# A change to a kernel

A Trainium2 kernel in Tile. Each change is traced through the code before it is run; then its result is given, and at the end why.

## The inputs

From the reference program:

~~~python
D_MODEL = 1024
BATCH = 1
SEQ = 1024
DEPTH = 1
PLE_DIM = 256
ATTN_HEADS = 8
ATTN_KV_HEADS = 2
ATTN_HEAD_DIM = 64
ATTN_GROUPS = ATTN_HEADS // ATTN_KV_HEADS
WINDOW = 128
ATTN_BLOCK = 128
ROPE_THETA = 10000.0
DN_HEADS = 4
DN_HEAD_DIM = 128
DN_CONV = 4
DN_CHUNK = 64
D_FF = 4 * D_MODEL
EPS = 1e-6
ATTN_Q = ATTN_HEADS * ATTN_HEAD_DIM
ATTN_KV = ATTN_KV_HEADS * ATTN_HEAD_DIM
DN_W = DN_HEADS * DN_HEAD_DIM
MIX_WIDTH = ATTN_Q + DN_W
SPLIT_SIZES = (ATTN_Q, ATTN_KV, ATTN_KV, DN_W, DN_W, DN_W, DN_W, DN_HEADS, DN_HEADS)
D_IN = sum(SPLIT_SIZES)
CONV_CH = 3 * DN_W
D_MIX = D_MODEL
POOL_WINDOWS = (2, 4, 8, 16)
POOL_GROUPS = len(POOL_WINDOWS)
POOL_CH = 64
POOL_WIDTH = POOL_GROUPS * POOL_CH
MAX_WIN = max(POOL_WINDOWS)
HGRN_WIDTH = D_MIX - POOL_WIDTH
HGRN_HEAD_DIM = 128
HGRN_HEADS = HGRN_WIDTH // HGRN_HEAD_DIM
CHUNK = 64
D_FF_2 = 4 * D_MODEL
RMS_EPS = 1e-5
IN_WIDTH = POOL_WIDTH + 4 * HGRN_WIDTH
_drawn_inputs = setup_inputs
def setup_inputs(seed=0):
    out = dict(first_inputs(seed))
    for name, value in second_inputs(seed + 1).items():
        if name != "x":
            out[name + "_2"] = value
    return out
def setup_inputs(seed=0):
    import zlib
    import numpy as np
    out = dict(_drawn_inputs(seed))
    spreads = {}
    factors = {'norm_mix': 3.431,
     'dn_norm': 5.731,
     'sinks': 64.0,
     'norm_mlp': 8.507,
     'norm_ple': 200.0,
     'p': 6.068,
     'w_ple_gate': 8.0,
     'w_ple_proj': 6.09}
    for name, (base, spread) in spreads.items():
        noise = np.random.default_rng([zlib.crc32(name.encode()), seed]).standard_normal(out[name].shape)
        drawn = base * np.exp(spread * noise) if base else spread * noise
        out[name] = __import__('jax').numpy.asarray(drawn.astype(out[name].dtype))
    for name, factor in factors.items():
        out[name] = (out[name] * factor).astype(out[name].dtype)
    return out
~~~

## The kernel

This version passes the check below. Parts that the changes do not touch are left out, as marked.

~~~python
import numpy as np
from contextlib import ExitStack
import concourse.bass as bass
import concourse.tile as tile
from concourse import mybir
from concourse._compat import with_exitstack
F32 = mybir.dt.float32
F32R = mybir.dt.float32r
I32 = mybir.dt.int32
ACTF = mybir.ActivationFunctionType
ALU = mybir.AluOpType
AX = mybir.AxisListType
S = 1024
D = 1024
KD = D // 128
H = 512
NC = S // 128
COLS = {}
_n = 0
for _name, _w in [
    ("norm_mix", 8), ("norm_mlp", 8), ("norm_ple", 8), ("norm_final", 8), ("norm_mix_2", 8),
    ("norm_mlp_2", 8), ("final_2", 8), ("conv", 48), ("dn_norm", 1), ("hgrn_g", 6), ("lb", 6),
    ("pool_scale", 2), ("a_log", 4), ("dt_bias", 4), ("sinks", 8), ("pool_inv", 2),
# ... lines 24 to 28 left out
_n = 0
for _name, _w in [
    ("ident", 128), ("ones", 128), ("triu", 128), ("slow", 128), ("perm", 128), ("masks", 7 * 128),
    ("amask", 256), ("sel", 8), ("pool_first", 32),
]:
    CC[_name] = (_n, _n + _w)
    _n += _w
NCONST = _n
TAPS = None
@with_exitstack
def block_kernel(ctx: ExitStack, tc: tile.TileContext, A):
    nc = tc.nc
    V, SC, G, PE = nc.vector, nc.scalar, nc.gpsimd, nc.tensor
    const = ctx.enter_context(tc.tile_pool(name="const", bufs=1))
# ... lines 43 to 50 stand in the diff
    def tl(pool, tag, bufs, w=H, dt=F32):
        return pool.tile([128, w], dt, tag=tag, name=tag, bufs=bufs)
    def tt(tag):
        return tl(pt, tag, TBUFS[tag])
    def tu():
        return pu.tile([128, H], F32R, tag="u", name="u")
    def mmps():
        return psm.tile([128, H], F32, tag="m", name="m")
    def axps():
        return psx.tile([128, H], F32, tag="x", name="x")
    def sm(w, tag):
        return tl(pt, tag, 3, w)
    def tap(name, t):
        if TAPS is not None and name in TAPS:
            nc.sync.dma_start(out=TAPS[name], in_=t)
    smalls = const.tile([128, NSMALL], F32, name="smalls")
    nc.scalar.dma_start(out=smalls, in_=A["smalls"])
    consts = const.tile([128, NCONST], F32, name="consts")
    nc.scalar.dma_start(out=consts, in_=A["consts"])
    def small(name, i=0, n=1):
        a = COLS[name][0] + i
        return smalls[:, a:a + n]
    def cst(name):
        a, b = CC[name]
        return consts[:, a:b]
    ident, ones, triu, slow = cst("ident"), cst("ones"), cst("triu"), cst("slow")
    def mask(l):
        return cst("masks")[:, l * 128:(l + 1) * 128]
    def b4(ap, n=4):
        return ap.unsqueeze(1).to_broadcast([128, n, 128])
    def g4(t, n=4):
        return t.rearrange("p (a b) -> p a b", a=n)
    def col4(ap3):
        return ap3.to_broadcast([128, ap3.shape[1], 128])
    def hs(h):
        return slice(h * H, (h + 1) * H)
    def cs(c):
        return slice(c * 128, (c + 1) * 128)
    def split(src, hi, lo):
        SC.copy(hi, src)
        V.tensor_tensor(lo, src, hi.bitcast(F32), ALU.subtract)
    def load_w(src):
        raw = tl(pw, "wr", 2, 1024)
        nc.sync.dma_start(out=raw, in_=src)
        hi, lo = tl(pw, "wh", 3, 1024, F32R), tl(pw, "wl", 3, 1024, F32R)
        split(raw, hi, lo)
        return hi, lo
    def acc(ps, w, off, x):
        whi, wlo = w
        for k, (xh, xl) in enumerate(x):
            s = slice(off + k * 128, off + (k + 1) * 128)
# ... lines 102 to 104 left out
    def rsqrt(v, r, a):
        V.tensor_scalar(r.bitcast(I32), v.bitcast(I32), 1, None, ALU.arith_shift_right)
        V.tensor_scalar(r.bitcast(I32), r.bitcast(I32), -1.0, float(0x5F3759DF), ALU.mult, ALU.add)
        for _ in range(3):
            V.tensor_tensor(a, r, r, ALU.mult)
            V.scalar_tensor_tensor(a, v, -0.5, a, ALU.mult, ALU.mult)
            V.scalar_tensor_tensor(r, a, 1.5, r, ALU.add, ALU.mult)
        return r
    def rms(x, eps):
        a = tt("ac")
        SC.activation(a, x[0], ACTF.Square)
        for k in range(1, KD):
            sq = tt("sq")
            SC.activation(sq, x[k], ACTF.Square)
            V.tensor_tensor(a, a, sq, ALU.add)
        ps = axps()
        for c in range(4):
            PE.matmul(ps[:, c:c + 1], a[:, cs(c)], ones[:, 0:1], start=True, stop=True)
# ... lines 123 to 129 stand in the diff
        return ps
    def normed(x, gname, eps):
        r = rms(x, eps)
        u = []
        for k in range(KD):
            f = tt("f")
            V.scalar_tensor_tensor(f, x[k], small(gname, k), r, ALU.mult, ALU.mult)
            hi, lo = tu(), tu()
# ... lines 138 to 144 stand in the diff
                for j, w in enumerate(ws):
# ... lines 146 to 151 stand in the diff
        if direct:
            hi, lo = tu(), tu()
            split(f, hi, lo)
            mix["u"][h, i] = (hi, lo)
        else:
            nc.scalar.dma_start(out=mix["d"][cs(i), hs(h)], in_=f)
    def mix_in(mix, h):
        x = []
        for i in range(KD):
            if (h, i) not in mix["u"]:
                f = tt("f")
                nc.scalar.dma_start(out=f, in_=mix["d"][cs(i), hs(h)])
                hi, lo = tu(), tu()
                split(f, hi, lo)
# ... lines 166 to 175 stand in the diff
            V.tensor_tensor(v, v, row, ALU.mult)
        V.tensor_scalar(v, v, 1.0 / 128, eps, ALU.mult, ALU.add)
        rsqrt(v, r, a)
# ... lines 179 to 188 stand in the diff
    u = []
    with scope("x0") as px:
        for h in range(2):
            x = []
            for k in range(KD):
                t = tl(px, "x", 16)
                nc.sync.dma_start(out=t, in_=A["xT"][cs(k), hs(h)])
                x.append(t)
            u.append(normed(x, "norm_mix", 1e-6))
    e1 = ctx.enter_context(ExitStack())
    p1 = e1.enter_context(scope("p1"))
    rawba = const.tile([128, 64], F32, name="rawba")
    nc.scalar.dma_start(out=rawba, in_=A["w_ba"])
    wba = tl(pw, "wh", 3, 1024, F32R)
    V.memset(wba.bitcast(F32), 0.0)
    w3 = wba.rearrange("p (k c) -> p k c", k=KD)
    r3 = rawba.rearrange("p (k c) -> p k c", k=KD)
    SC.copy(w3[:, :, 0:8], r3)
    V.tensor_tensor(w3[:, :, 8:16], r3, w3[:, :, 0:8].bitcast(F32), ALU.subtract)
    baF = tl(p1, "y", 9)
    baT = axps()
    for h in range(2):
        ps = mmps()
        for k in range(KD):
            PE.matmul(ps, wba[:, cs(k)], u[h][k][0], start=(k == 0), stop=False)
            PE.matmul(ps, wba[:, cs(k)], u[h][k][1], start=False, stop=(k == KD - 1))
        SC.copy(baF[0:16, :], ps[0:16, :])
        for c in range(4):
            o = (4 * h + c) * 8
            PE.matmul(baT[:, o:o + 8], baF[0:16, cs(c)], cst("sel")[0:16, :], start=True, stop=True)
    ba = const.tile([128, 64], F32, name="ba")
    V.tensor_copy(ba, baT[:, 0:64])
    ba3 = ba.rearrange("p (c x) -> p c x", c=NC)
    def c3(name, w=32):
        t = const.tile([128, w], F32, name=name)
        return t, t.rearrange("p (c x) -> p c x", x=4)
    beta, beta3 = c3("beta")
    tmp, tmp3 = c3("tmp")
    SC.activation(beta3, ba3[:, :, 0:4], ACTF.Sigmoid)
    xa, xa3 = c3("xa")
    V.tensor_tensor(xa3, ba3[:, :, 4:8], small("dt_bias", 0, 4).unsqueeze(1).to_broadcast([128, NC, 4]), ALU.add)
    ea = const.tile([128, 4], F32, name="ea")
    SC.activation(ea, small("a_log", 0, 4), ACTF.Exp)
    SC.activation(tmp, xa, ACTF.Abs)
    SC.activation(tmp, tmp, ACTF.Exp, scale=-1.0)
    zz, _ = c3("zz")
    V.tensor_scalar(zz, tmp, 2.0, None, ALU.add)
    V.reciprocal(zz, zz)
    V.tensor_tensor(zz, zz, tmp, ALU.mult)
    z2, _ = c3("z2")
    V.tensor_tensor(z2, zz, zz, ALU.mult)
    V.tensor_scalar(tmp, z2, 1.0 / 17, 1.0 / 15, ALU.mult, ALU.add)
    for i in (13, 11, 9, 7, 5, 3, 1):
        V.tensor_tensor(tmp, tmp, z2, ALU.mult)
        V.tensor_scalar(tmp, tmp, 1.0 / i, None, ALU.add)
    V.scalar_tensor_tensor(tmp, tmp, 2.0, zz, ALU.mult, ALU.mult)
    V.scalar_tensor_tensor(tmp, xa, 0.0, tmp, ALU.max, ALU.add)
    gg, gg3 = c3("gg")
    V.tensor_tensor(gg3, tmp3, ea.unsqueeze(1).to_broadcast([128, NC, 4]), ALU.mult)
    V.tensor_scalar(gg, gg, -1.0, None, ALU.mult)
    ps = axps()
    PE.matmul(ps[:, 0:32], triu, gg, start=True, stop=True)
    PE.matmul(ps[:, 32:64], slow, gg, start=True, stop=True)
    PE.matmul(ps[:, 64:96], ones, gg, start=True, stop=True)
    dec, dec3 = c3("dec", 96)
    SC.activation(dec, ps[:, 0:96], ACTF.Exp)
    eG3, ekd3, dl3 = dec3[:, 0:8], dec3[:, 8:16], dec3[:, 16:24]
    neg, neg3 = c3("neg")
    V.tensor_scalar(neg, dec[:, 0:32], -1.0, None, ALU.mult)
    tap("gg", gg)
    tap("beta", beta)
    def attn_in(pool):
        cosT, sinT = tl(pool, "cos", 1, S), tl(pool, "sin", 1, S)
        nc.scalar.dma_start(out=cosT, in_=A["cos"])
        nc.scalar.dma_start(out=sinT, in_=A["sin"])
# ... lines 264 to 329 stand in the diff
        y = []
        z = tl(p1, "z", 4)
        def ev(i, h, ps):
            if i == 3:
                SC.activation(z, ps, ACTF.Sigmoid)
                V.tensor_tensor(z, ps, z, ALU.mult)
                return
            x = tl(p1, "x", 4, H + 3)
            tail = tails[:, (j * 3 + i) * 3:(j * 3 + i) * 3 + 3]
            SC.copy(x[:, 3:], ps)
            G.tensor_copy(x[:, 0:3], tail)
            if h == 0:
                G.tensor_copy(tail, x[:, H:])
            cw = lambda tp: small("conv", (i * 4 + j) * 4 + tp)
            t = tl(p1, "y", 9)
            SC.activation(t, x[:, 3:], ACTF.Copy, scale=cw(3))
            for s in (1, 2, 3):
                V.scalar_tensor_tensor(t, x[:, 3 - s:3 - s + H], cw(3 - s), t, ALU.mult, ALU.add)
            r = tt("r")
# ... lines 349 to 356 stand in the diff
        c0 = h * 4
        sl = lambda t3: t3[:, c0:c0 + 4, j:j + 1]
        flat = lambda t3: t3[:, c0:c0 + 4, j]
        if j == 0 and h == 0:
            tap("qF", qF)
            tap("kF", kF)
# ... lines 363 to 369 stand in the diff
        n2, rn, w8 = sm(8, "n2"), sm(8, "rn"), sm(8, "w8")
        V.tensor_scalar(n2, ps[:, 0:8], 1e-6, None, ALU.add)
        rsqrt(n2, rn, w8)
        kn, bb, qs = sm(4, "kn"), sm(4, "bb"), sm(4, "qs")
        V.tensor_tensor(kn, n2[:, 4:8], rn[:, 4:8], ALU.mult)
# ... lines 375 to 399 stand in the diff
        L = tl(pool, "L", 2)
        SC.copy(L, ps)
# ... lines 402 to 407 stand in the diff
                PE.transpose(px[:, cs(c)], X[:, cs(c)], ident)
            py = axps()
            for c in range(4):
                PE.matmul(py[:, cs(c)], L[:, cs(c)], X[:, cs(c)], start=True, stop=True)
# ... lines 412 to 427 stand in the diff
        vr = tl(pool, "vr", 1)
        V.tensor_tensor(g4(vr), g4(ps), col4(kn.unsqueeze(2)), ALU.mult)
        ps = axps()
        for c in range(4):
# ... lines 432 to 501 stand in the diff
                if h == 0:
                    hid.append((tl(p2, "hid", 10, S, F32R), tl(p2, "hid", 10, S, F32R)))
                hi, lo = hid[i]
                r = tt("r")
# ... lines 506 to 512 stand in the diff
                for h in range(2):
                    for i in range(2):
                        for m2 in range(2):
                            m = (2 * p + i) * 2 + m2
# ... lines 517 to 527 stand in the diff
            for k in range(2):
                t = tt("f")
                nc.scalar.dma_start(out=t, in_=A["pT"][cs(k), hs(h)])
# ... lines 531 to 537 stand in the diff
            nc.sync.dma_start(out=raw, in_=A["w_proj"][i])
            hi, lo = tl(p2, "hid", 10, S, F32R), tl(p2, "hid", 10, S, F32R)
            split(raw, hi, lo)
            wp.append((hi, lo))
        def ple_ev(i, h, ps):
            r = tt("r")
            SC.activation(r, ps, ACTF.Sigmoid)
            p2_ = axps()
# ... lines 546 to 560 stand in the diff
    V.tensor_tensor(lbm, small("lb", 0, 6), small("lb", 0, 6), ALU.subtract)
    SC.activation(lbm, lbm, ACTF.Exp)
    V.reciprocal(lbs, lbm)
    V.tensor_tensor(lbm, lbm, lbs, ALU.mult)
    V.tensor_tensor(lbs, lbm, lbm, ALU.subtract)
    V.tensor_scalar(lbm, lbs, -1.0, 1.0, ALU.mult, ALU.add)
# ... lines 567 to 577 stand in the diff
            G.tensor_tensor(s[:, 1:], x[i][:, 1:], x[i][:, :S - 1], ALU.add)
            if i == 1:
                s2 = tb()
                G.tensor_copy(s2[:, 0:2], s[:, 0:2])
                G.tensor_tensor(s2[:, 2:], s[:, 2:], s[:, :S - 2], ALU.add)
                s = tb()
                G.tensor_copy(s[:, 0:4], s2[:, 0:4])
                G.tensor_tensor(s[:, 4:], s2[:, 4:], s2[:, :S - 4], ALU.add)
            w = 2 if i == 0 else 8
            s2 = tb()
            G.tensor_copy(s2[0:64, :], s[0:64, :])
            G.tensor_copy(s2[64:128, 0:w], s[64:128, 0:w])
            G.tensor_tensor(s2[64:128, w:], s[64:128, w:], s[64:128, :S - w], ALU.add)
            V.scalar_tensor_tensor(s[:, 16:], s2[:, 16:], small("pool_inv", i), x[i][:, 16:], ALU.mult, ALU.subtract)
# ... lines 592 to 625 stand in the diff
        def scores(mk):
            for h in range(2):
                ps = axps()
# ... lines 629 to 656 stand in the diff
            states = []
            for c in range(4):
                states.append(st)
                new = tl(p3, "S", 6, 128)
                if st is None:
                    V.tensor_copy(new, pk[:, cs(c)])
# ... lines 663 to 699 stand in the diff
    def put(name, v):
        c[: v.shape[0], CC[name][0]:CC[name][0] + v.shape[1]] = v
    put("ident", np.eye(128))
    put("ones", np.ones((128, 128)))
    put("triu", i[:, None] <= i[None, :])
    put("slow", i[:, None] > i[None, :])
    put("perm", (i[:, None] ^ 32) == i[None, :])
    ms = []
    for l in range(7):
        b = 1 << l
        same = (i[:, None] // (2 * b)) == (i[None, :] // (2 * b))
        ms.append(same & ((i[:, None] // b) % 2 == 0) & ((i[None, :] // b) % 2 == 1))
    put("masks", np.concatenate(ms, 1))
    prev = np.where(i[None, :] > i[:, None], 0.0, -1e30)
    cur = np.where(i[None, :] <= i[:, None], 0.0, -1e30)
    put("amask", np.concatenate([prev, cur], 1))
    put("sel", (np.arange(16)[:, None] % 8) == np.arange(8)[None, :])
    first = np.zeros((128, 32))
    for t in range(2):
        for half in range(2):
            win = (2, 4, 8, 16)[2 * t + half]
            first[half * 64:half * 64 + 64, t * 16:(t + 1) * 16] = 1.0 / np.minimum(np.arange(16) + 1, win)
    put("pool_first", first)
    return c
def _rope():
    inv = (1.0 / (np.float32(10000.0) ** (np.arange(32, dtype=np.float32) * np.float32(2.0 / 64)))).astype(np.float32)
    ang = (np.arange(S, dtype=np.float32)[:, None] * inv[None, :]).astype(np.float32).astype(np.float64)
# ... lines 727 to 735 left out
def _arrays(x, p, norm_mix, w_in, conv_w, a_log, dt_bias, dn_norm, sinks, w_o, norm_mlp, w_up, w_down,
            norm_ple, w_ple_gate, w_ple_proj, norm_final, norm_mix_g_2, w_in_2, pool_w_2, pool_scale_2,
            hgrn_lb_logits_2, hgrn_norm_g_2, w_out_2, norm_mlp_g_2, w_up_2, w_down_2, final_norm_g_2):
    a = {}
    a["xT"] = x[0].T
    a["pT"] = p[0, 0].T
# ... lines 742 to 796 left out
~~~

## The check

Each version is built for the chip and then run in the instruction-level simulator with its race detector on. The run must end, and the outputs must be finite and agree with the reference within bounds. A version can fail by a data race, a semaphore race, a deadlock, NaN or inf, wrong values, a read of memory that it has not written, or a refusal by the build. The simulator fills memory that was never written with NaN and refuses most reads of bytes that still belong to an earlier tile. Tile gives a tile its slot at its first write; tiles of one tag take their slots in the order in which the code first writes them, while other ready work may be reordered; a deadlock over slots is found when the kernel is built. The race detector takes semaphore waits and drains, with what follows from them, as order. Queue order serves between TensorE's matmuls and transposes, except in the row-tile case below; on another engine it does not order a compute instruction's write after an earlier compute instruction's read, whatever the distance. It also counts as data races, when nothing orders them, two engines on one PSUM bank and 32-partition quadrant, reads included; two matmuls from different row tiles of one tiling mode into one bank and quadrant; and two Pool instructions in which different Q7 cores both read or both write the same 16 partitions, the cores being counted from each operand's start partition. A wait on an engine's compute instruction covers its earlier compute instructions. Most reads of SBUF or PSUM bytes last written under another tensor's name are refused, padding included.

## Change 1, to the kernel above

~~~diff
--- before.py
+++ after.py
@@ -43,8 +43,8 @@
     pt = ctx.enter_context(tc.tile_pool(name="pt", bufs=2))
     pw = ctx.enter_context(tc.tile_pool(name="pw", bufs=3))
     pu = ctx.enter_context(tc.tile_pool(name="pu", bufs=32))
-    psm = ctx.enter_context(tc.tile_pool(name="psm", bufs=3, space=bass.MemoryType.PSUM))
-    psx = ctx.enter_context(tc.tile_pool(name="psx", bufs=5, space=bass.MemoryType.PSUM))
+    psm = ctx.enter_context(tc.tile_pool(name="psm", bufs=2, space=bass.MemoryType.PSUM))
+    psx = ctx.enter_context(tc.tile_pool(name="psx", bufs=6, space=bass.MemoryType.PSUM))
     dram = ctx.enter_context(tc.tile_pool(name="dram", bufs=1, space=bass.MemoryType.DRAM))
     def scope(name):
         return tc.tile_pool(name=name, bufs=1, reuse_waits="tile")
@@ -123,7 +123,7 @@
         v, r, w = sm(4, "v4"), sm(4, "r4"), sm(4, "a4")
         V.tensor_scalar(v, ps[:, 0:4], 1.0 / D, eps, ALU.mult, ALU.add)
         rsqrt(v, r, w)
-        d = tt("sq")
+        d = tt("ac")
         V.tensor_tensor(g4(d), b4(ident), col4(r.unsqueeze(2)), ALU.mult)
         ps = axps()
         PE.matmul(ps, ones, d, start=True, stop=True)
@@ -138,7 +138,7 @@
             split(f, hi, lo)
             u.append((hi, lo))
         return u
-    def proj(u, srcs, evac, halves=(0, 1)):
+    def proj(u, srcs, evac, halves=(0, 1), between=None):
         for i in range(0, len(srcs), 2):
             ws = [load_w(s) for s in srcs[i:i + 2]]
             for h in halves:
@@ -146,6 +146,30 @@
                     ps = mmps()
                     acc(ps, w, 0, u[h])
                     evac(i + j, h, ps)
+                    yield
+                if between is not None and h == 0 and i + 2 >= len(srcs):
+                    between()
+    def run(*tasks):
+        for t in tasks:
+            for _ in t:
+                pass
+    def weave(tasks, width, fill=None, rate=1.0):
+        tasks, live, due = list(tasks), [], 0.0
+        while tasks or live:
+            while tasks and len(live) < width:
+                live.append(tasks.pop(0))
+                if len(live) > 1:
+                    break
+            for t in list(live):
+                if next(t, "end") == "end":
+                    live.remove(t)
+            due += rate
+            while due >= 1:
+                due -= 1
+                if fill is not None:
+                    next(fill, None)
+        if fill is not None:
+            run(fill)
     def mix_new(name):
         return {"d": dram.tile([D, S], F32, name=name), "u": {}}
     def mix_out(mix, i, h, f, direct):
@@ -166,10 +190,10 @@
                 mix["u"][h, i] = (hi, lo)
             x.append(mix["u"][h, i])
         return x
-    def head_out(o, eps, gcol, gate, mix, i, h, direct, row=None):
-        sq = tt("sq")
+    def head_out(pool, o, eps, gcol, gate, mix, i, h, direct, row=None):
+        sq = tl(pool, "tmp", NTMP)
         SC.activation(sq, o, ACTF.Square)
-        v, r, a = sm(4, "v4"), sm(4, "r4"), sm(4, "a4")
+        v, r, a = sm(4, "hv"), sm(4, "hr"), sm(4, "ha")
         V.tensor_reduce(v, g4(sq), AX.X, ALU.add)
         if row is not None:
             V.tensor_tensor(v, v, row, ALU.mult)
@@ -179,10 +203,11 @@
         if row is not None:
             V.tensor_tensor(r, r, row, ALU.mult)
         G.tensor_tensor(g4(o), g4(o), col4(r.unsqueeze(2)), ALU.mult)
+        yield
         ps = axps()
         for c in range(4):
             PE.transpose(ps[:, cs(c)], o[:, cs(c)], ident)
-        f = tt("f")
+        f = tl(pool, "tmp", NTMP)
         V.scalar_tensor_tensor(f, ps, gcol, gate, ALU.mult, ALU.mult)
         mix_out(mix, i, h, f, direct)
     mix = mix_new("mix1")
@@ -264,66 +289,67 @@
         dst = [tl(pool, f"qk{i}", 1, S) for i in range(5)]
         vT = tl(pool, "vT", 1, S)
         def ev(i, h, ps):
-            x = tt("e")
-            SC.copy(x, ps)
+            x = tl(pool, "e", 1)
+            SC.activation(x, ps, ACTF.Copy, scale=0.125 if i < 4 else 1.0)
+            pp = axps()
             if i < 5:
-                pp = axps()
                 PE.matmul(pp, cst("perm"), x, start=True, stop=True)
                 t = tt("r")
                 V.tensor_tensor(t, pp, sinT[:, hs(h)], ALU.mult)
                 G.tensor_tensor(x, x, cosT[:, hs(h)], ALU.mult)
                 G.tensor_tensor(dst[i][:, hs(h)], x, t, ALU.add)
             else:
-                pp = axps()
                 for c in range(4):
                     PE.transpose(pp[:, cs(c)], x[:, cs(c)], ident)
                 SC.copy(vT[:, hs(h)], pp)
-        proj(u, [A["w_in"][16 + i] for i in range(6)], ev)
-        return dst[:4], dst[4], vT
-    def attn(pool, qr, kr, vT):
-        for n in range(NC):
-            first = n == 0
-            w = 128 if first else 256
-            k0 = n * 128 if first else (n - 1) * 128
-            po = axps()
-            for kv in range(2):
-                r = slice(kv * 64, kv * 64 + 64)
-                e = tl(pool, "prob", 2, 1024)
-                e3 = e[:, :4 * w].rearrange("p (j k) -> p j k", j=4)
-                am = cst("amask")[:, 256 - w:256]
-                for jj in range(2):
-                    ps = axps()
-                    p3 = ps[:, :2 * w].rearrange("p (j k) -> p j k", j=2)
-                    for i in range(2):
-                        PE.matmul(p3[:, i], qr[2 * jj + i][r, cs(n)], kr[r, k0:k0 + w], start=True, stop=True)
-                    V.scalar_tensor_tensor(e3[:, 2 * jj:2 * jj + 2], p3, 0.125,
-                                           am.unsqueeze(1).to_broadcast([128, 2, w]), ALU.mult, ALU.add)
-                m = sm(4, "am")
-                V.tensor_reduce(m, e3, AX.X, ALU.max)
-                sk = small("sinks", kv * 4, 4)
-                V.tensor_tensor(m, m, sk, ALU.max)
-                den = sm(4, "ad")
-                V.tensor_tensor(den, sk, m, ALU.subtract)
-                SC.activation(den, den, ACTF.Exp)
-                V.tensor_scalar(m, m, -1.0, None, ALU.mult)
-                for i in range(4):
-                    SC.activation(e3[:, i], e3[:, i], ACTF.Exp, bias=m[:, i:i + 1])
-                s4 = sm(4, "as")
-                V.tensor_reduce(s4, e3, AX.X, ALU.add)
-                V.tensor_tensor(den, den, s4, ALU.add)
-                V.reciprocal(den, den)
-                G.tensor_tensor(e3, e3, den.unsqueeze(2).to_broadcast([128, 4, w]), ALU.mult)
-                for q in range(w // 128):
-                    pp = axps()
-                    for i in range(4):
-                        PE.transpose(pp[:, cs(i)], e3[:, i, cs(q)], ident)
-                    pT = tt("r")
-                    SC.copy(pT, pp)
-                    b = (k0 // 128 + q) * 128 + kv * 64
-                    PE.matmul(po[r, :], vT[:, b:b + 64], pT, start=(q == 0), stop=(q == w // 128 - 1))
-            f = tt("f")
-            SC.copy(f, po)
-            nc.scalar.dma_start(out=mix["d"][0:512, cs(n)].rearrange("(i p) t -> p i t", p=128), in_=g4(f))
+        return (dst[:4], dst[4], vT), proj(u, [A["w_in"][16 + i] for i in range(6)], ev)
+    def attn(pool, qr, kr, vT, n, kv):
+        w = 128 if n == 0 else 256
+        k0 = n * 128 + 128 - w
+        nb = w // 128
+        r = slice(kv * 64, kv * 64 + 64)
+        am = cst("amask")[:, 256 - w:256].unsqueeze(1).to_broadcast([128, 2, w])
+        po = axps()
+        for jj in range(2):
+            ps = axps()
+            p3 = ps[:, :2 * w].rearrange("p (j k) -> p j k", j=2)
+            for i in range(2):
+                PE.matmul(p3[:, i], qr[2 * jj + i][r, cs(n)], kr[r, k0:k0 + w], start=True, stop=True)
+            e = tl(pool, "prob", 4)
+            e3 = e[:, :2 * w].rearrange("p (j k) -> p j k", j=2)
+            V.tensor_tensor(e3, p3, am, ALU.add)
+            yield
+            m, nm, den, s2 = sm(2, "am"), sm(2, "an"), sm(2, "ad"), sm(2, "as")
+            sk = small("sinks", kv * 4 + 2 * jj, 2)
+            V.tensor_reduce(m, e3, AX.X, ALU.max)
+            V.tensor_tensor(m, m, sk, ALU.max)
+            V.tensor_scalar(nm, m, -1.0, None, ALU.mult)
+            for i in range(2):
+                SC.activation(e3[:, i], e3[:, i], ACTF.Exp, bias=nm[:, i:i + 1], accum_out=s2[:, i:i + 1])
+            V.tensor_tensor(den, sk, m, ALU.subtract)
+            SC.activation(den, den, ACTF.Exp)
+            V.tensor_tensor(den, den, s2, ALU.add)
+            V.reciprocal(den, den)
+            for i in range(2):
+                V.tensor_scalar(e3[:, i], e3[:, i], den[:, i:i + 1], None, ALU.mult)
+            yield
+            pp = axps()
+            for q in range(nb):
+                for i in range(2):
+                    PE.transpose(pp[:, cs(2 * q + i)], e3[:, i, cs(q)], ident)
+            pT = tl(pool, "pT", 2)
+            SC.copy(pT[:, :2 * w], pp[:, :2 * w])
+            yield
+            for q in range(nb):
+                b = k0 + q * 128
+                PE.matmul(po[r, jj * 256:jj * 256 + 256], vT[:, b + kv * 64:b + kv * 64 + 64],
+                          pT[:, q * 256:q * 256 + 256], start=(q == 0), stop=(q == nb - 1))
+        f = tl(pool, "f", 1)
+        SC.copy(f[r, :], po[r, :])
+        nc.scalar.dma_start(
+            out=mix["d"][0:512, cs(n)].rearrange("(i q) t -> q i t", q=128)[r],
+            in_=f[r, :].rearrange("p (i t) -> p i t", i=4),
+        )
     tails = const.tile([128, 36], F32, name="tails")
     V.memset(tails, 0.0)
     def delta_in(j, h):
@@ -349,8 +375,7 @@
             SC.activation(r, t, ACTF.Sigmoid)
             G.tensor_tensor(t, t, r, ALU.mult)
             y.append(t)
-        proj(u, [A["w_in"][4 * j + i] for i in range(4)], ev, (h,))
-        return y, z
+        return (y, z), proj(u, [A["w_in"][4 * j + i] for i in range(4)], ev, (h,))
     states = {}
     def delta(pool, j, h, y, z):
         qF, kF, vF = y
@@ -363,7 +388,7 @@
             tap("vF", vF)
         ps = axps()
         for i in range(2):
-            sq = tt("sq")
+            sq = tl(pool, "tmp", NTMP)
             SC.activation(sq, y[i], ACTF.Square)
             for c in range(4):
                 PE.matmul(ps[:, 4 * i + c:4 * i + c + 1], sq[:, cs(c)], ones[:, 0:1], start=True, stop=True)
@@ -375,25 +400,27 @@
         V.tensor_tensor(bb, rn[:, 4:8], rn[:, 4:8], ALU.mult)
         V.tensor_tensor(bb, bb, flat(beta3), ALU.mult)
         V.tensor_scalar(qs, rn[:, 0:4], 128.0 ** -0.5, None, ALU.mult)
-        gt = tt("e")
+        gt = tl(pool, "tmp", NTMP)
         G.tensor_tensor(g4(gt), b4(triu), col4(sl(gg3)), ALU.mult)
         ps = axps()
         PE.matmul(ps, slow, gt, start=True, stop=True)
         dT = tl(pool, "dT", 1)
         SC.activation(dT, ps, ACTF.Exp)
         G.tensor_tensor(g4(dT), g4(dT), b4(triu), ALU.mult)
-        dB = tl(pool, "dB", 1)
-        G.tensor_tensor(g4(dB), g4(dT), col4(bb.unsqueeze(2)), ALU.mult)
+        yield
         ps = axps()
         for c in range(4):
             PE.matmul(ps[:, cs(c)], kF[:, cs(c)], kF[:, cs(c)], start=True, stop=True)
         U = tl(pool, "U", 1)
-        V.tensor_tensor(U, ps, dB, ALU.mult)
+        for c in range(4):
+            V.scalar_tensor_tensor(U[:, cs(c)], ps[:, cs(c)], bb[:, c:c + 1], dT[:, cs(c)], ALU.mult, ALU.mult)
+        yield
         ps = axps()
         for c in range(4):
             PE.matmul(ps[:, cs(c)], kF[:, cs(c)], qF[:, cs(c)], start=True, stop=True)
         aT = tl(pool, "aT", 2)
         V.tensor_tensor(aT, ps, dT, ALU.mult)
+        yield
         ps = axps()
         for c in range(4):
             PE.transpose(ps[:, cs(c)], U[:, cs(c)], ident)
@@ -402,6 +429,7 @@
         X = tl(pool, "X", 2)
         V.tensor_tensor(g4(X), g4(U), b4(mask(0)), ALU.mult)
         V.tensor_tensor(g4(X), b4(ident), g4(X), ALU.subtract)
+        yield
         for l in range(1, 7):
             px = axps()
             for c in range(4):
@@ -412,16 +440,19 @@
             Y, T = tl(pool, "Y", 2), tl(pool, "T", 2)
             SC.copy(T, px)
             V.tensor_tensor(g4(Y), g4(py), b4(mask(l)), ALU.mult)
+            yield
             pz = axps()
             for c in range(4):
                 PE.matmul(pz[:, cs(c)], T[:, cs(c)], Y[:, cs(c)], start=True, stop=True)
             V.tensor_tensor(X, X, pz, ALU.subtract)
+            yield
         ps = axps()
         for c in range(4):
             PE.transpose(ps[:, cs(c)], kF[:, cs(c)], ident)
         nkg, kd = tl(pool, "nkg", 1), tl(pool, "kd", 2)
         V.tensor_tensor(g4(nkg), g4(ps), col4(sl(neg3)), ALU.mult)
         V.tensor_tensor(g4(kd), g4(ps), col4(sl(ekd3)), ALU.mult)
+        yield
         ps = axps()
         for c in range(4):
             PE.transpose(ps[:, cs(c)], vF[:, cs(c)], ident)
@@ -432,70 +463,74 @@
             PE.matmul(ps[:, cs(c)], nkg[:, cs(c)], X[:, cs(c)], start=True, stop=True)
         wT = tl(pool, "wT", 2)
         SC.copy(wT, ps)
+        yield
         ps = axps()
         for c in range(4):
             PE.matmul(ps[:, cs(c)], X[:, cs(c)], vr[:, cs(c)], start=True, stop=True)
         un = tl(pool, "un", 2)
         V.tensor_tensor(g4(un), g4(ps), col4(bb.unsqueeze(2)), ALU.mult)
         st = states.get(j)
-        before = []
-        for c in range(4):
-            before.append(st)
+        c1 = 1 if st is None else 0
+        pq = axps()
+        for c in range(4):
+            yield
             if st is not None:
+                PE.matmul(pq[:, cs(c)], qF[:, cs(c)], st, start=True, stop=True)
                 pv = axps()
                 PE.matmul(pv[:, 0:128], wT[:, cs(c)], st, start=True, stop=True)
                 V.scalar_tensor_tensor(un[:, cs(c)], pv[:, 0:128], bb[:, c:c + 1], un[:, cs(c)], ALU.mult, ALU.add)
             pk = axps()
             PE.matmul(pk[:, 0:128], kd[:, cs(c)], un[:, cs(c)], start=True, stop=True)
-            new = tl(pool, "S", 11, 128)
+            new = tl(pool, "S", 6, 128)
             if st is None:
                 SC.copy(new, pk[:, 0:128])
             else:
                 V.scalar_tensor_tensor(new, st, dl3[:, c0 + c, j:j + 1], pk[:, 0:128], ALU.mult, ALU.add)
             st = new
         states[j] = st
+        yield
         po = axps()
         for c in range(4):
             PE.matmul(po[:, cs(c)], aT[:, cs(c)], un[:, cs(c)], start=True, stop=True)
-        c1 = 1 if before[0] is None else 0
-        pq = axps()
-        for c in range(c1, 4):
-            PE.matmul(pq[:, cs(c)], qF[:, cs(c)], before[c], start=True, stop=True)
-        o = tt("f")
+        o = tl(pool, "tmp", NTMP)
         if c1:
             SC.copy(o[:, 0:128], po[:, 0:128])
         r = slice(c1 * 128, H)
         V.tensor_tensor(g4(o[:, r], 4 - c1), g4(pq[:, r], 4 - c1), col4(eG3[:, c0 + c1:c0 + 4, j:j + 1]), ALU.mult)
         V.tensor_tensor(o[:, r], o[:, r], po[:, r], ALU.add)
-        head_out(o, 1e-6, small("dn_norm"), z, mix, 4 + j, h, h == 1 or j >= 2, qs)
+        yield from head_out(pool, o, 1e-6, small("dn_norm"), z, mix, 4 + j, h, h == 1 or j >= 2, qs)
     i_ = {}
+    def delta_ins(*jh):
+        for j, h in jh:
+            x, t = delta_in(j, h)
+            yield from t
+            i_[j, h] = x
+    def after(fill, key, make):
+        while key not in i_:
+            next(fill, None)
+        yield from make(*i_.pop(key))
     with scope("attn") as pool:
-        qkv = attn_in(pool)
-        i_[0, 0] = delta_in(0, 0)
-        i_[1, 0] = delta_in(1, 0)
-        attn(pool, *qkv)
+        qkv, t = attn_in(pool)
+        run(t, delta_ins((0, 0)))
+        weave([attn(pool, *qkv, n, kv) for n in range(NC) for kv in range(2)], 3,
+              delta_ins((1, 0), (2, 0)), 0.1)
     with scope("delta") as pool:
         order = [(j, h) for h in range(2) for j in range(4)]
-        for n, (j, h) in enumerate(order):
-            delta(pool, j, h, *i_.pop((j, h)))
-            if n + 2 < len(order):
-                i_[order[n + 2]] = delta_in(*order[n + 2])
+        fill = delta_ins(*order[3:])
+        weave([after(fill, jh, lambda *x, jh=jh: delta(pool, *jh, *x)) for jh in order], 2, fill, 0.2)
     e1.close()
-    def add_out(mix, W, src):
-        hh = [[None] * KD, [None] * KD]
+    def add_out(mix, W, src, between):
         def ev(i, h, ps):
             x = tl(p2, "h", 16)
             nc.scalar.dma_start(out=x, in_=src[cs(i), hs(h)])
             V.tensor_tensor(x, ps, x, ALU.add)
             hh[h][i] = x
-        proj([mix_in(mix, h) for h in range(2)], [W[i] for i in range(KD)], ev)
-        return hh
+        run(proj([mix_in(mix, h) for h in range(2)], [W[i] for i in range(KD)], ev, between=between))
     def taph(name):
         for h in range(2):
             for k in range(KD):
                 tap(f"{name}{h}{k}", hh[h][k])
-    def mlp(up, dn, gname, eps):
-        u = [normed(hh[h], gname, eps) for h in range(2)]
+    def mlp(u, up, dn, between):
         for g in range(8):
             hid = []
             def ev(i, h, ps):
@@ -506,7 +541,7 @@
                 SC.activation(r, ps, ACTF.Relu)
                 V.tensor_tensor(r, r, r, ALU.mult)
                 split(r, hi[:, hs(h)], lo[:, hs(h)])
-            proj(u, [up[4 * g + i] for i in range(4)], ev)
+            run(proj(u, [up[4 * g + i] for i in range(4)], ev))
             x = [[(a[:, hs(h)], b[:, hs(h)]) for a, b in hid] for h in range(2)]
             for p in range(2):
                 ws = [load_w(dn[4 * g + 2 * p + i]) for i in range(2)]
@@ -517,11 +552,23 @@
                             ps = mmps()
                             acc(ps, ws[i], m2 * 512, x[h])
                             V.tensor_tensor(hh[h][m], hh[h][m], ps, ALU.add)
+                    if h == 0 and g == 7 and p == 1:
+                        between()
+    class Normed(list):
+        def __init__(self, gname, eps):
+            self.f = lambda h: normed(hh[h], gname, eps)
+        def __call__(self):
+            self.append(self.f(len(self)))
     xs = dram.tile([D, S], F32, name="xs")
+    hh = [[None] * KD, [None] * KD]
     with scope("p2") as p2:
-        hh = add_out(mix, A["w_o"], A["xT"])
+        un = Normed("norm_mlp", 1e-6)
+        add_out(mix, A["w_o"], A["xT"], un)
+        un()
         taph("h1_")
-        mlp(A["w_up"], A["w_down"], "norm_mlp", 1e-6)
+        ug = Normed("norm_ple", 1e-6)
+        mlp(un, A["w_up"], A["w_down"], ug)
+        ug()
         taph("h2_")
         pp_ = [[], []]
         for h in range(2):
@@ -531,7 +578,6 @@
                 hl = tl(p2, "hid", 10, S, F32R)
                 split(t, hl[:, 0:H], hl[:, H:])
                 pp_[h].append((hl[:, 0:H], hl[:, H:]))
-        u = [normed(hh[h], "norm_ple", 1e-6) for h in range(2)]
         wp = []
         for i in range(2):
             raw = tl(pw, "wr", 2, 1024)
@@ -546,15 +592,50 @@
             acc(p2_, wp[i // 4], (i % 4) * 256, pp_[h])
             V.tensor_tensor(r, r, p2_, ALU.mult)
             G.tensor_tensor(hh[h][i], hh[h][i], r, ALU.add)
-        proj(u, [A["w_gate"][i] for i in range(KD)], ple_ev)
-        taph("h3_")
         u = []
-        for h in range(2):
-            r = rms(hh[h], 1e-6)
+        def norms():
+            h = len(u)
+            sums = [tt("ac"), tt("ac")]
             for k in range(KD):
-                V.scalar_tensor_tensor(hh[h][k], hh[h][k], small("norm_final", k), r, ALU.mult, ALU.mult)
+                for i, a in enumerate(sums):
+                    sq = a if k == 0 else tt("sq")
+                    SC.activation(sq, hh[h][k], ACTF.Square, scale=small("norm_final", k) if i else 1.0)
+                    if k:
+                        (V if i else G).tensor_tensor(a, a, sq, ALU.add)
+            ps = axps()
+            for i, a in enumerate(sums):
+                for c in range(4):
+                    PE.matmul(ps[:, 4 * i + c:4 * i + c + 1], a[:, cs(c)], ones[:, 0:1], start=True, stop=True)
+            v, r, w = [sm(4, f"v4{i}") for i in range(2)], [sm(4, f"r4{i}") for i in range(2)], sm(4, "a4")
+            V.tensor_scalar(v[0], ps[:, 0:4], 1.0 / D, 1e-6, ALU.mult, ALU.add)
+            rsqrt(v[0], r[0], w)
+            V.tensor_tensor(v[1], r[0], r[0], ALU.mult)
+            V.scalar_tensor_tensor(v[1], v[1], 1.0 / D, ps[:, 4:8], ALU.mult, ALU.mult)
+            V.tensor_scalar(v[1], v[1], 1e-5, None, ALU.add)
+            rsqrt(v[1], r[1], w)
+            V.tensor_tensor(r[1], r[1], r[0], ALU.mult)
+            R = []
+            for i in range(2):
+                d = tt("ac")
+                V.tensor_tensor(g4(d), b4(ident), col4(r[1 - i].unsqueeze(2)), ALU.mult)
+                p = axps()
+                PE.matmul(p, ones, d, start=True, stop=True)
+                R.append(p)
+            uu = []
+            for k in range(KD):
+                f = tt("f")
+                V.scalar_tensor_tensor(f, hh[h][k], gfm[:, k:k + 1], R[0], ALU.mult, ALU.mult)
+                hi, lo = tu(), tu()
+                split(f, hi, lo)
+                uu.append((hi, lo))
+            u.append(uu)
+            for k in range(KD):
+                V.scalar_tensor_tensor(hh[h][k], hh[h][k], small("norm_final", k), R[1], ALU.mult, ALU.mult)
                 nc.scalar.dma_start(out=xs[cs(k), hs(h)], in_=hh[h][k])
-            u.append(normed(hh[h], "norm_mix_2", 1e-5))
+        gfm = const.tile([128, KD], F32, name="gfm")
+        V.tensor_tensor(gfm, small("norm_final", 0, KD), small("norm_mix_2", 0, KD), ALU.mult)
+        run(proj(ug, [A["w_gate"][i] for i in range(KD)], ple_ev, between=norms))
+        norms()
         taph("x2_")
     lbs = const.tile([128, 6], F32, name="lbs")
     lbm = const.tile([128, 6], F32, name="lbm")
@@ -567,11 +648,12 @@
     mix = mix_new("mix2")
     wbd = const.tile([128, 256], F32, name="wbd")
     nc.scalar.dma_start(out=wbd, in_=A["pool_w"])
-    def pool_mix(u):
+    def pool_in():
         x = [tb(), tb()]
         def ev(i, h, ps):
             SC.copy(x[i][:, hs(h)], ps)
-        proj(u, [A["w_in_2"][i] for i in range(2)], ev)
+        return x, proj(u, [A["w_in_2"][i] for i in range(2)], ev)
+    def pool_mix(x):
         for i in range(2):
             s = tb()
             G.tensor_copy(s[:, 0:1], x[i][:, 0:1])
@@ -592,34 +674,34 @@
             V.tensor_tensor(s[:, 0:16], s2[:, 0:16], cst("pool_first")[:, i * 16:(i + 1) * 16], ALU.mult)
             V.tensor_tensor(s[:, 0:16], s[:, 0:16], x[i][:, 0:16], ALU.subtract)
             for h in range(2):
+                yield
                 ps = axps()
                 PE.matmul(ps, wbd[:, cs(i)], s[:, hs(h)], start=True, stop=True)
-                f = tt("f")
+                f = tl(p3, "tmp", NTMP)
                 SC.activation(f, ps, ACTF.Copy, scale=small("pool_scale", i))
                 mix_out(mix, i, h, f, False)
     def hgrn_in(j):
         q, f, k, vT = tb(), tb(), tb(), tb()
         gs = [tl(p3, "g", 4), tl(p3, "g", 4)]
         def ev(i, h, ps):
-            e = tt("e")
+            if i == 1:
+                kh, fh = k[:, hs(h)], f[:, hs(h)]
+                SC.activation(kh, ps, ACTF.Sigmoid, scale=-1.0)
+                SC.activation(fh, ps, ACTF.Sigmoid)
+                G.tensor_scalar(kh, kh, lbm[:, j:j + 1], None, ALU.mult)
+                G.tensor_scalar(fh, fh, lbm[:, j:j + 1], lbs[:, j:j + 1], ALU.mult, ALU.add)
+                return
+            e = tl(p3, "e", 2)
             if i == 2:
                 SC.copy(e, ps)
                 pp = axps()
                 for c in range(4):
                     PE.transpose(pp[:, cs(c)], e[:, cs(c)], ident)
                 SC.copy(vT[:, hs(h)], pp)
-                return
-            if i == 1:
-                kh, fh = k[:, hs(h)], f[:, hs(h)]
-                SC.activation(kh, ps, ACTF.Sigmoid, scale=-1.0)
-                SC.activation(fh, ps, ACTF.Sigmoid)
-                G.tensor_scalar(kh, kh, lbm[:, j:j + 1], None, ALU.mult)
-                G.tensor_scalar(fh, fh, lbm[:, j:j + 1], lbs[:, j:j + 1], ALU.mult, ALU.add)
             else:
                 SC.activation(e, ps, ACTF.Sigmoid)
                 V.tensor_tensor(q[:, hs(h)] if i == 0 else gs[h], ps, e, ALU.mult)
-        proj(u, [A["w_in_2"][2 + 4 * j + i] for i in range(4)], ev)
-        return q, f, k, vT, gs
+        return (q, f, k, vT, gs), proj(u, [A["w_in_2"][2 + 4 * j + i] for i in range(4)], ev)
     def hgrn(j, q, f, k, vT, gs):
         sc = tb()
         G.memset(sc, 0.0)
@@ -629,28 +711,30 @@
                 for c in range(4):
                     PE.matmul(ps[:, cs(c)], k[:, cs(4 * h + c)], q[:, cs(4 * h + c)], start=True, stop=True)
                 V.copy_predicated(g4(sc[:, hs(h)]), b4(mk.bitcast(I32)), g4(ps))
-        scores(ident)
+                yield
+        yield from scores(ident)
         V.tensor_tensor(q, q, f, ALU.mult)
         tot = f
         for l in range(7):
             b = 1 << l
-            scores(mask(l))
+            yield from scores(mask(l))
             nb = S // (2 * b)
             t4 = tot[:, :2 * nb].rearrange("p (n x) -> p n x", x=2)
             q4 = q.rearrange("p (n x b) -> p n x b", x=2, b=b)
             k4 = k.rearrange("p (n x b) -> p n x b", x=2, b=b)
             V.tensor_tensor(q4[:, :, 1], q4[:, :, 1], t4[:, :, 0:1].to_broadcast([128, nb, b]), ALU.mult)
             G.tensor_tensor(k4[:, :, 0], k4[:, :, 0], t4[:, :, 1:2].to_broadcast([128, nb, b]), ALU.mult)
-            new = tl(p3, "tot", 2)
-            G.tensor_tensor(new[:, :nb], t4[:, :, 0], t4[:, :, 1], ALU.mult)
+            new = tl(p3, f"tot{l}", 1 if l < 4 else 2, nb)
+            G.tensor_tensor(new, t4[:, :, 0], t4[:, :, 1], ALU.mult)
             tot = new
         st = None
         for h in range(2):
             ps = axps()
             for c in range(4):
                 PE.transpose(ps[:, cs(c)], k[:, cs(4 * h + c)], ident)
-            kT = tt("r")
+            kT = tl(p3, "kT", 1)
             SC.copy(kT, ps)
+            yield
             pk = axps()
             for c in range(4):
                 PE.matmul(pk[:, cs(c)], kT[:, cs(c)], vT[:, cs(4 * h + c)], start=True, stop=True)
@@ -663,37 +747,49 @@
                 else:
                     V.scalar_tensor_tensor(new, st, tot[:, 4 * h + c:4 * h + c + 1], pk[:, cs(c)], ALU.mult, ALU.add)
                 st = new
+            yield
             po = axps()
             for c in range(4):
                 n = 4 * h + c
                 PE.matmul(po[:, cs(c)], sc[:, cs(n)], vT[:, cs(n)], start=True, stop=states[c] is None)
                 if states[c] is not None:
                     PE.matmul(po[:, cs(c)], q[:, cs(n)], states[c], start=False, stop=True)
-            o = tt("f")
+            o = tl(p3, "tmp", NTMP)
             SC.copy(o, po)
-            head_out(o, 1e-5, small("hgrn_g", j), gs[h], mix, 2 + j, h, j >= 4)
+            yield from head_out(p3, o, 1e-5, small("hgrn_g", j), gs[h], mix, 2 + j, h, j >= 4)
+    i_ = {}
+    def hgrn_ins(*js):
+        for j in js:
+            x, t = hgrn_in(j)
+            yield from t
+            i_[j] = x
     with scope("p3") as p3:
         def tb():
-            return tl(p3, "b", 15, S)
-        prev = hgrn_in(0)
-        for j in range(1, 6):
-            nxt = hgrn_in(j)
-            hgrn(j - 1, *prev)
-            prev = nxt
-        hgrn(5, *prev)
-        pool_mix(u)
+            return tl(p3, "b", 14, S)
+        run(hgrn_ins(0, 1))
+        fill = hgrn_ins(2, 3, 4, 5)
+        weave([after(fill, j, lambda *x, j=j: hgrn(j, *x)) for j in range(4)], 1, fill, 0.35)
+        x, t = pool_in()
+        weave([pool_mix(x), hgrn(4, *i_.pop(4)), hgrn(5, *i_.pop(5))], 3, t, 1.0)
     with scope("p4") as p2:
-        hh = add_out(mix, A["w_out_2"], xs)
+        un = Normed("norm_mlp_2", 1e-5)
+        add_out(mix, A["w_out_2"], xs, un)
+        un()
         taph("h5_")
-        mlp(A["w_up_2"], A["w_down_2"], "norm_mlp_2", 1e-5)
-        taph("h6_")
-        for h in range(2):
+        def final():
+            h = final.h
+            final.h += 1
             r = rms(hh[h], 1e-5)
             for k in range(KD):
                 t = tt("f")
                 V.scalar_tensor_tensor(t, hh[h][k], small("final_2", k), r, ALU.mult, ALU.mult)
                 nc.sync.dma_start(out=A["out"][cs(k), hs(h)], in_=t)
-TBUFS = {"sq": 2, "ac": 1, "e": 2, "r": 2, "f": 2}
+        final.h = 0
+        mlp(un, A["w_up_2"], A["w_down_2"], final)
+        final()
+        taph("h6_")
+NTMP = 3
+TBUFS = {"sq": 2, "ac": 2, "r": 2, "f": 2}
 def _consts():
     c = np.zeros((128, NCONST), np.float32)
     i = np.arange(128)
~~~

### Trace

1. Hunks in order.
- PSUM pools: `psm` 3 to 2, `psx` 5 to 6, still 8 banks.
- `rms`: `d` moves from tag "sq" to "ac".
- `proj` becomes a generator with a `between` hook; `run`, `weave` are new.
- `head_out` becomes a generator, with pool tag "tmp" and new small tags.
- Attention: 0.125 is folded into q; one generator per (n, kv); tags "prob" 4, "pT" 2, "f" 1; `accum_out`.
- `delta_in` and `delta`: generators; `dB` gone; "S" 11 to 6; `pq` is filled in the state loop.
- `delta_ins`, `after` and two `weave` calls.
- `add_out`, `mlp`, `Normed`, `norms`: norms of half 0 move before half 1 of the last projection pair.
- `pool_in`/`pool_mix` split; `hgrn` woven; "b" 15 to 14; tags "totN", "kT", "e" in p3.
- `final`, `NTMP`, `TBUFS`.

2. `rms` with "ac" 2: `a` is tile 1, `d` tile 2. In `norms`, the two `sums` fill both slots, then both `d` follow. Does the first `d` wait for ever? The `sums` are last read by the matmuls into `ps`, which come before both `d`. The `r` values depend only on `ps`. It closes.

3. Attention banks. `po` takes its slot at its first write, the matmul after `pT`. Three live tasks hold at most three `po`; three banks remain for `ps` and `pp`, each evacuated by V or SC before its task needs the next result. The fill, `delta_in`, uses only tag "m". Accumulation: columns jj*256 to +256 form one group, finished with `stop` before the jj=1 group starts in the same bank. The Trainium skill's PSUM page says a second `first_mm` clears only bits, so the finished jj=0 data stay. kv=0 writes partitions 0-63, kv=1 64-127, now in separate tiles, and `SC.copy(f[r, :], po[r, :])` reads only those written.

4. Attention values. Scores are q*0.125 times k, plus the mask, as before. `e3` holds two heads 2*jj and 2*jj+1; `sk` starts at kv*4+2*jj. For n=1, w=256, k0=0, nb=2: `pp` column block 2q+i, and `pT[:, q*256:...]` takes both heads of block q. The first n has w=128, nb=1, and only `pT[:, :256]` is written and read. `V.tensor_tensor(e3, p3, am, ...)` has one PSUM input, which is legal.

5. Delta state loop. For h=0, c=0, `st` is None, so `pq[:, 0:128]` stays unwritten; reads start at `c1 * 128` = 128. For c=1 `pq` is written from the state before the update, as `before[c]` was. "S" with 6: in the h=1 half four states are held, and two running tasks need one new tile each, 6 in all; each old state is released after its update. `order` pairs (0,1) with (1,1), well after (0,0) ended, so `states.get(j)` is set.

6. Delta inputs. "y" 9 holds (0,0), (1,0), (2,0). The fill (3,0) needs tiles 10 to 12, released by (0,0) or (1,0). Those tasks use neither "m" nor "r", so a stalled fill cannot hold what they need. "u" has 32 slots, all held by `u`. The first direct tiles are in `head_out` of (2,0), after the fill has traced the last h=0 projection, of (3,0); that frees 16 slots, and the direct tiles total 4 + 8 = 12.

7. Hooks. In `add_out` `between` runs after h=0 of the last pair, so every `hh[0][i]` is set and the 16 tiles of input half 0 have had their last read. In `mlp` it runs at g=7, p=1, h=0, after m 4 to 7 of half 0. In the gate projection `norms` rewrites `hh[0]` in place after its last `ple_ev`. These close. In `norms`, the second norm uses 1/D times r0 squared times the weighted sum, plus 1e-5, which is right.

8. hgrn slots. "b" 14: j=0 and 1 take 8, `sc` 1, j=2's inputs 4: 13. "g" 4: the fifth tile is written at fill step 6, near round 18, while `gs[0]` of j=0 is read near round 20. The stalled fill step holds one "m" and one "e", neither used by `hgrn`. Fill step 7, which takes an "x" bank, comes in code after that read. No cycle.

9. Pool branch. Who writes `x[0]` before its first read? `x, t = pool_in()` runs `x = [tb(), tb()]`, defines `ev`, and calls `proj(...)`. `proj` contains `yield`, so this call issues nothing: no weight load, no matmul, no `SC.copy(x[i][:, hs(h)], ps)`. These wait for the first `next(t)`.

10. `weave([pool_mix(x), hgrn(4, ...), hgrn(5, ...)], 3, t, 1.0)`. Inside, the list `live` gets `pool_mix`, length 1, then `hgrn(4)`, length 2, break. Next comes `for t in list(live): if next(t, "end") == "end"`, so `pool_mix` is advanced first. Only afterwards does `due += rate` reach 1 and `next(fill, None)` run the first step. There is no `after(...)` wrapper around `pool_mix`, unlike the four earlier `hgrn` tasks.

11. First advance of `pool_mix`, i=0: `s = tb()`, `G.tensor_copy(s[:, 0:1], x[i][:, 0:1])`, `G.tensor_tensor(s[:, 1:], x[i][:, 1:], x[i][:, :S - 1], ALU.add)`, then the s2 copies and sums and the V operations with `x[i][:, 16:]` and `x[i][:, 0:16]`. The first `yield` stands in the later `for h in range(2)`. So all 1024 columns of `x[0]` are read with no writer traced before them. Could the earlier fill have produced them? It was `hgrn_ins(2, 3, 4, 5)`, writing its own q, f, k, vT. Could the scheduler move the writes up? Dependencies follow traced order, so the later copy is a write after a read and must stay behind it.

12. Middle trip: round 1's fill writes `x[0]` half 0, round 2's writes `x[1]` half 0. Advance 2 of `pool_mix` does the h=0 matmul, advance 3 the h=1 matmul and then, after `mix_out` of h=1, advance onward to i=1. At that advance, `pool_mix` would find half 1 of both tiles only if four fill steps had run. After round 3 three fill steps are done: `x[0]` h0, `x[1]` h0, `x[0]` h1. Correction of the count: advance 1 ends at the yield before h=0, advance 2 at the yield before h=1, and advance 3 finishes h=1 and enters i=1, when only two fill steps have run. So `x[1][:, 512:]` is unwritten there too. Two separate reads precede their writes.

13. Weighing. Every schedule meets step 11, since code order fixes it. The tile `x[0]` has no slot and no data at the read; whether the builder rejects it or the simulator meets NaN or another tile's bytes, the cause is a read of memory not written. A stall over the slot that is never given is a lesser possibility. The other places closed. The forecast is a failure by an unwritten read in `pool_mix`.

Verdict before the run: it reads memory that it has not written, or goes out of bounds (chance of passing: 3 in 100).

### Result

The version failed with a data race.

~~~text
RaceCondition: Single-core race (core 0)
READ(b_14112) without proper synchronization with prior op WRITE(b_12611) which is Pool instruction #235, but this READ is only synchronized with Pool instructions through #231.
Prior Instruction I-13889 :  PL TensorTensor wait:S[PE_49]>=7832 out=[dt.float32@b_12611_set:[[1024, 128], [64, 16], [1, 32]]] in=[dt.float32@b_12611_set:[[1024, 128], [64, 16], [1, 32]], dt.float32@tot4_13829_set+1:[[32, 128], [2, 16], [0, 32]]] op=AluOpType.mult  update:S[Pool_49]++1
Current Instruction I-14115 :  PL TensorCopy wait:S[DMAHW5_49]>=416 out=[dt.float32@b_14114_set:[[1024, 128], [1, 1]]] in=[dt.float32@b_14112_set:[[1024, 128], [1, 1]]] 
~~~

## Trying a fix

Steps 9 to 12 hold. `b_14112` is likely `x[0]`, read by the Pool copy into `b_14114`, likely `s`; not yet written, it is checked against `b_12611`, an earlier `hgrn`'s `k`. All four steps of `t` must precede `pool_mix`.

~~~diff
--- before.py
+++ after.py
@@ -771,5 +771,6 @@
         weave([after(fill, j, lambda *x, j=j: hgrn(j, *x)) for j in range(4)], 1, fill, 0.35)
         x, t = pool_in()
-        weave([pool_mix(x), hgrn(4, *i_.pop(4)), hgrn(5, *i_.pop(5))], 3, t, 1.0)
+        run(t)
+        weave([pool_mix(x), hgrn(4, *i_.pop(4)), hgrn(5, *i_.pop(5))], 3)
     with scope("p4") as p2:
         un = Normed("norm_mlp_2", 1e-5)
~~~

`run(t)` traces all four copies into both halves of `x[0]` and `x[1]` before any pooling read. Tag "b" then peaks at 8 inputs, two `x`, two `sc` and two sums, exactly 14, and the sums free themselves. The three tasks stay woven. The main risk is a hidden race: Pool instructions starting at partition 64 now lie among full-height ones of `hgrn`, on other Q7 cores. Later parts are also unproven. Chance of passing: 66 in 100.

The patched version passed the check.

The run confirms that tracing all four evacuations first removes the reported race. It reported no race for the feared Pool instructions, and the patched version was not run on a chip. "All four steps of `t` must precede `pool_mix`" is too strong: its first advance needs three, and the fourth, `x[1][:, 512:]`, is due before its third. The patch cures the fault but gives up the pool projection as fill among the woven tasks.

## Why change 1 failed

A read is ordered only behind writes already traced. That follows from the code's order: a later write of the same tile can only be a write after that read. Before the change, `pool_mix(u)` called a plain `proj`, so each `SC.copy(x[i][:, hs(h)], ps)` was traced before the first pooling read. On a chip, by the code's own order, the pooling sums would use an old head's bytes.

The trace in hindsight. Steps 9 to 11 reach the cause, and the message confirms them. Step 13 goes wrong in the class: "whether the builder rejects it or the simulator meets NaN or another tile's bytes, the cause is a read of memory not written". It never asked what the race detector would say of such a read. The message shows that the read had an address, in bytes that `b_12611` had used.

The printed code gives the missing fact. Tag "b" has 14 slots. Heads 0 to 3 take 5 tiles each and heads 4 and 5 have taken 4 each, 28 tiles before `x[0]`. The slot therefore most likely had an earlier tenant, and a read with no prior write of its own tile had no traced reason to wait for that tenant's accesses. That one of them was a recent Pool write is known from the message, not from the count. That makes a race report a real candidate. That it comes before the stale-bytes refusal is shown by the run, not by the code.

Step 12's corrected count holds, but the run stopped before that second read. The patched version does not have the slip, since `run(t)` drains all four steps before `pool_mix` is advanced.

To carry over. When straight calls become generators, check that each consumer is held until its producer's steps have been traced, as `after` does. If a tile in a recycled slot is read before its first write, weigh a race with the slot's old tenant as well as an unwritten read.
